# A change to a kernel

A Trainium2 kernel in Tile for eight cores. Each change is traced through the code before it is run; then its result is given, and at the end why.

## The inputs

From the reference program:

~~~python
D_MODEL = 1024
BATCH = 1
SEQ = 128
DEPTH = 1
DEC_BATCH = 1
DEC_SEQ = 128
PAST_LEN = 128
GRID_W = 64
D_MIX = D_MODEL
CONV_CH = D_MIX // 2
RWKV_DIM = D_MIX - CONV_CH
HEAD_DIM = 64
RWKV_HEADS = RWKV_DIM // HEAD_DIM
CONV_WIDTH = 31
DECAY_LORA = 64
ICLR_LORA = 64
GATE_LORA = 128
N_EXPERTS = 32
TOP_K = 4
D_FF = D_MODEL
SWIGLU_LIMIT = 7.0
SWIGLU_ALPHA = 1.702
ROUTE_BLOCK = 128
RMS_EPS = 1e-6
LN_EPS = 1e-5
GN_EPS = 64e-5
N_MOD = 6
IN_COLS = 2 * CONV_CH + 3 * RWKV_DIM
kernel_name = 'hybrid_conv_rwkv7_moe_diffusion_step'
~~~

The reference program's inputs, by name, type and shape, before any split over the cores:

~~~text
x_prompt: bfloat16 [1, 128, 1024]
x_sample: bfloat16 [1, 128, 1024]
state_wkv_fwd: bfloat16 [1, 1, 8, 64, 64]
state_wkv_bwd: bfloat16 [1, 1, 8, 64, 64]
c: bfloat16 [1, 1024]
c_ctx: bfloat16 [1024]
ada_w: bfloat16 [1, 1024, 6144]
ada_b: bfloat16 [1, 6144]
pre_mix_g: bfloat16 [1, 1024]
post_mix_g: bfloat16 [1, 1024]
pre_ffn_g: bfloat16 [1, 1024]
post_ffn_g: bfloat16 [1, 1024]
w_in: bfloat16 [1, 1024, 2560]
w_out: bfloat16 [1, 1024, 1024]
conv_w: bfloat16 [1, 31, 512]
conv_b: bfloat16 [1, 512]
conv_ln_g: bfloat16 [1, 512]
conv_ln_b: bfloat16 [1, 512]
rw_w0: bfloat16 [1, 2, 512]
rw_w1: bfloat16 [1, 2, 1024, 64]
rw_w2: bfloat16 [1, 2, 64, 512]
rw_a0: bfloat16 [1, 2, 512]
rw_a1: bfloat16 [1, 2, 1024, 64]
rw_a2: bfloat16 [1, 2, 64, 512]
rw_g1: bfloat16 [1, 1024, 128]
rw_g2: bfloat16 [1, 128, 512]
rw_k_k: bfloat16 [1, 512]
rw_k_a: bfloat16 [1, 512]
rw_r_k: bfloat16 [1, 8, 64]
rw_gn_g: bfloat16 [1, 512]
rw_gn_b: bfloat16 [1, 512]
router_w: bfloat16 [1, 1024, 32]
router_b: bfloat16 [1, 32]
w_gu: bfloat16 [1, 32, 1024, 2048]
b_gu: bfloat16 [1, 32, 2048]
w_down: bfloat16 [1, 32, 1024, 1024]
b_down: bfloat16 [1, 32, 1024]
~~~

## The kernel

This version passes the check below. Parts that the changes do not touch are left out, as marked.

~~~python
import numpy as np
import ml_dtypes
import concourse.bass as bass
import concourse.tile as tile
from concourse import mybir
F32 = mybir.dt.float32
BF = mybir.dt.bfloat16
AF = mybir.ActivationFunctionType
OP = mybir.AluOpType
ALL = ("core_a", "core_b", "hbm")
GROUPS = [list(range(8))]
CAP = 96
NPASS = (256 + CAP - 1) // CAP
DECAY = float(np.exp(-0.5))
def input_shard_spec():
    return {
        "state_wkv_fwd": (None, None, ALL, None, None),
        "state_wkv_bwd": (None, None, ALL, None, None),
        "conv_w": (None, None, ALL),
        "conv_b": (None, ALL),
        "rw_w0": (None, None, ALL),
        "rw_w2": (None, None, None, ALL),
        "rw_a0": (None, None, ALL),
        "rw_a2": (None, None, None, ALL),
        "rw_g2": (None, None, ALL),
        "rw_k_k": (None, ALL),
        "rw_k_a": (None, ALL),
        "rw_r_k": (None, ALL, None),
        "rw_gn_g": (None, ALL),
        "rw_gn_b": (None, ALL),
        "w_gu": (None, ALL, None, None),
        "b_gu": (None, ALL, None),
        "w_down": (None, ALL, None, None),
        "b_down": (None, ALL, None),
    }
def kernel(tc, ins, outs):
    nc = tc.nc
    V, S, G, T = nc.vector, nc.scalar, nc.gpsimd, nc.tensor
    nc.scalar.preload_act_table_set("natural_log_exp_and_others")
    p = np.arange(128)
    ident = (p[:, None] == p[None, :])
    u_s, u_i = p[:, None] < p[None, :], p[:, None] <= p[None, :]
    l_s, l_i = p[:, None] > p[None, :], p[:, None] >= p[None, :]
# ... lines 44 to 51 left out
    parts = [("ident", ident), ("us", u_s), ("ui", u_i), ("ls", l_s), ("li", l_i), ("id64", id64),
             ("sel0", sel0), ("sel1", sel1), ("hb", hb), ("bo64", bo64), ("iota", iota), ("cols", cols)]
# ... lines 54 to 65 left out
    P = pe.__enter__()
    gu_t = [P.tile([128, 8, 2048], BF, name=f"gu{e}") for e in range(2)]
    dn_t = [P.tile([128, 8, 1024], BF, name=f"dn{e}") for e in range(2)]
    cst = P.tile([128, ncst], BF, name="cst")
    pay = P.tile([32, 1024], BF, name="pay")
    payg = P.tile([32, 32], BF, name="payg")
    allpay = P.tile([128, 2, 1024], BF, name="allpay")
    allg = P.tile([128, 2, 32], BF, name="allg")
    x1r = P.tile([64, 512], F32, name="x1r")
    ggr = P.tile([64, 512], F32, name="ggr")
    identf = P.tile([128, 128], F32, name="identf")
    onesf = P.tile([128, 128], F32, name="onesf")
    meanf = P.tile([128, 128], F32, name="meanf")
    hbf = P.tile([128, 64], F32, name="hbf")
    bgT = P.tile([128, 64], F32, name="bgT")
    bdn = P.tile([4, 1024], BF, name="bdn")
    epst = P.tile([128, 4], F32, name="epst")
    def C(n):
        return cst[:, off[n][0]:off[n][1]]
# ... lines 85 to 89 left out
    W = tp.__enter__()
    psp = tc.psum_pool(name="psA", bufs=8)
    PS = psp.__enter__()
    cnt = [0]
    def after(a, b, sync=True):
        tc.add_manual_dep(a.ins, b.ins.name, mybir.DependencyInfo(
            mybir.DependencyClass.Sync if sync else mybir.DependencyClass.NoSync, mybir.DependencyReason.DATA), reason="order")
    def ps(shape, dt=F32):
        cnt[0] += 1
        return PS.tile(shape, dt, name=f"ps{cnt[0]}", tag="ps", bufs=6)
    def px(shape, dt=F32):
        cnt[0] += 1
        return PS.tile(shape, dt, name=f"px{cnt[0]}", tag="px", bufs=2)
    def w(name, shape, dt=F32, **k):
        return W.tile(shape, dt, name=name, **k)
    def vec(name, tag):
        return W.tile([128, 256], F32, name=name, tag=tag)
# ... lines 107 to 109 left out
    wts = P.tile([128, 8, 704], BF, name="wts", tag="g2a")
    lora = wts[:, :, 0:384].rearrange("p k (i n) -> p k i n", i=3)
    wpr = wts[:, :, 384:704].rearrange("p k (i n) -> p k i n", i=5)
    early = P.tile([128, 8192], BF, name="early", tag="g2b")
    xr_t = early[:, 0:2048].rearrange("p (q n) -> p q n", q=2)
    adaA = early[:, 2048:4096].rearrange("p (k n) -> p k n", k=8)
    adaB = early[:, 4096:8192].rearrange("p (k n) -> p k n", k=8)
    crow = w("crow", [16, 128], BF)
    rowsA = w("rowsA", [56, 128], BF)
    R_KK, R_KA, R_W0, R_A0, R_RK, R_CB, R_CW, R_POST, R_FFN, R_PFF, R_LG, R_LB = 0, 1, 2, 3, 4, 5, 6, 37, 45, 53, 61, 69
    NR1, NR2 = 37, 77
    rows = w("rows", [NR2, 128], BF)
    rows2 = w("rows2", [40, 128], BF)
# ... lines 123 to 128 left out
    bgr = w("bgr", [64, 128], BF)
    xo = w("xo", [32, 1024], BF)
# ... lines 131 to 142 left out
    def wload(sl):
        dma(out=wpr[:, :, sl, :], in_=win_v[:, :, sl, bass.ds(pid_sp * 64, 64)])
    def dup(ap):
        return ap.unsqueeze(1).broadcast_to([ap.shape[0], 2, 64])
    def row2(r, n=1):
        return rows[r:r + n, :].rearrange("r (h c) -> r h c", h=2)
# ... lines 149 to 166 left out
    def load_gu(e, t, ks=range(8), k0=0, cols=1024):
        return [dma(out=t[:, k - k0, c:c + cols], in_=ins["w_gu"][0, e, k * 128:(k + 1) * 128, c:c + cols])
                for k in ks for c in range(0, 2048, cols)]
    def load_dn(e, t, cols=1024):
        return [dma(out=t[:, k, c:c + cols], in_=ins["w_down"][0, e, k * 128:(k + 1) * 128, c:c + cols])
                for k in range(8) for c in range(0, 1024, cols)]
# ... lines 173 to 190 left out
    V.tensor_copy(identf[:], C("ident"))
# ... lines 192 to 203 left out
    V.tensor_tensor(cs[:, :, 2:4], cTv, cs[:, :, 0:2], OP.subtract)
    def mods(ada, nj, name):
        pm = px([128, nj, 4])
        for j in range(nj):
            for k in range(8):
                T.matmul(pm[:, j, :], ada[:, k, j * 128:(j + 1) * 128], cs[:, k, :], start=(k == 0), stop=(k == 7))
        mo = w(name, [128, nj, 2])
        t = w(name + "t", [128, nj, 2])
        S.copy(t[:], pm[:, :, 0:2])
        V.tensor_tensor(mo[:], t[:], pm[:, :, 2:4], OP.add)
        return mo
    def gather(dst, src, pattern, stream):
        with tc.collective(replica_groups=GROUPS, shared_outs=[dst], sems=1, stream=stream) as cc:
            (recv,) = cc.sems
            cc.remote_dma_broadcast_einops(dst, src, remote_sem=recv, repeat=pattern)
            cc.wait_inc(recv, 16, acquire=[dst])
    def a2a(dst, src, pattern, stream):
        with tc.collective(replica_groups=GROUPS, shared_outs=[dst], sems=1, stream=stream) as cc:
            (recv,) = cc.sems
            cc.remote_dma_broadcast_einops(dst, src, remote_sem=recv, rearrange=pattern)
            cc.wait_inc(recv, 16, acquire=[dst])
# ... lines 225 to 229 left out
    fvA = w("fvA", [128, 56])
# ... lines 231 to 246 left out
            V.tensor_scalar(dg[:, a, q, :], C("ident"), rsp[:, a, q:q + 1], None, OP.mult)
# ... lines 248 to 270 left out
    fv = w("fv", [128, NR2])
    fvc = V.tensor_copy(fv[:, 0:NR1], prow2[:])
    after(fvc, last_ht, False)
    def col(r):
        return fv[:, r:r + 1]
# ... lines 276 to 304 left out
    cdg = w("cdg", [128, 31, 64], BF)
# ... lines 306 to 310 left out
    def proj_multi(lhss):
        pp = [ps([128, 256]) for _ in lhss]
        for k in range(8):
            for a in range(2):
                for i, lhs in enumerate(lhss):
                    T.matmul(pp[i][:], lhs(k), hT[:, a, k, :], start=(k == 0 and a == 0), stop=(k == 7 and a == 1))
        return pp
# ... lines 318 to 329 left out
    T.matmul(p_a[:], w2f[:, 1, :], ta[:], start=True, stop=True)
    def sigmoid(out, in_, nbias, tmp=None):
        t = out if tmp is None else tmp
        if nbias is None:
            S.activation(t, in_, AF.Exp, scale=-1.0)
        else:
            S.activation(t, in_, AF.Exp, scale=-1.0, bias=nbias)
        S.activation(t, t, AF.Ln, bias=1.0)
        S.activation(out, t, AF.Exp, scale=-1.0)
    lw = vec("lw", "vC")
    sigmoid(lw[:], p_w[:], nw0a0[:, 0:1])
    V.tensor_scalar(lw[:], lw[:], -DECAY, None, OP.mult)
    av = vec("av", "vD")
    sigmoid(av[:], p_a[:], nw0a0[:, 1:2])
    kf = vec("kf", "vE")
    S.copy(kf[0:64, :], p_rk[64:128, :])
    V.tensor_copy(kf[64:128, :], p_rk[64:128, :])
    rf = vec("rf", "vF")
    S.copy(rf[64:128, :], p_rk[0:64, :])
    V.tensor_copy(rf[0:64, :], p_rk[0:64, :])
    kk = vec("kk", "vG")
    V.tensor_scalar(kk[:], kf[:], col(R_KK), None, OP.mult)
    kk2 = vec("kk2", "vH")
    V.tensor_tensor(kk2[:], kk[:], kk[:], OP.mult)
    p_kn = ps([128, 256])
    T.matmul(p_kn[:], bo64f[:], kk2[:], start=True, stop=True)
    V.tensor_scalar(kk2[:], p_kn[:], 1e-24, None, OP.max)
    S.activation(kk2[:], kk2[:], AF.Ln)
    S.activation(kk2[:], kk2[:], AF.Exp, scale=-0.5)
    V.tensor_tensor(kk[:], kk[:], kk2[:], OP.mult)
    p_v = ps([128, 2, 64])
# ... lines 361 to 363 left out
                T.matmul(p_v[:, q, :], hT[:, a, k, q * 128:(q + 1) * 128], wpr[:, k, 4, :],
                         start=(k == 0 and a == 0), stop=(k == 7 and a == 1))
    vt = w("vt", [128, 2, 64])
    S.copy(vt[:], p_v[:])
    (p_c,) = proj_multi([lambda k: wts[:, k, 384:384 + 128]])
    (p_g,) = proj_multi([lambda k: lora[:, k, 2, :]])
    mB = mods(adaB, 4, "mB")
    mgr = w("mgr", [128, 8, 8])
    gather(mgr[:], mB[:].rearrange("p j s -> p (j s)"), "R p f -> S p R f", "b")
    p_xo = px([128, 8, 32], BF)
    for c in range(8):
        T.transpose(p_xo[:, c, :], xo[:, c * 128:(c + 1) * 128], C("ident")[0:32, 0:32])
    xoT = W.tile([128, 8, 2, 16], F32, name="xoT", tag="vG")
    V.tensor_copy(xoT[:].rearrange("p c q t -> p c (q t)"), p_xo[:])
    p_bg = px([128, 64], BF)
    T.transpose(p_bg[:], bgr[:], C("ident")[0:64, 0:64])
    V.tensor_copy(bgT[:], p_bg[:])
    prow3 = px([128, 40], BF)
    T.transpose(prow3[:], rows2[:], C("ident")[0:40, 0:40])
    V.tensor_copy(fv[:, NR1:NR2], prow3[:])
    mg = w("mg", [128, 4, 8, 2])
    V.tensor_tensor(mg[:].rearrange("p j c s -> p (j c) s"), mgr[:].rearrange("p r (m s) -> p (r m) s", m=4),
                    fvA[:, 16:48].unsqueeze(2).broadcast_to([128, 32, 2]), OP.add)
    def fcol(r):
        return fv[:, r:r + 8].unsqueeze(2).broadcast_to([128, 8, 2])
    gg1 = w("gg1", [128, 8, 2])
    V.tensor_tensor(gg1[:], mg[:, 0], fcol(R_POST), OP.mult)
    gs2 = w("gs2", [128, 8, 2])
    V.scalar_tensor_tensor(gs2[:], mg[:, 2], 1.0, fcol(R_FFN), OP.add, OP.mult)
    gg2 = w("gg2", [128, 8, 2])
    V.tensor_tensor(gg2[:], mg[:, 3], fcol(R_PFF), OP.mult)
    cl = vec("cl", "vA")
    ones1 = onesf[:]
    for q in range(2):
        qs = slice(q * 128, (q + 1) * 128)
        V.tensor_tensor_scan(cl[:, qs], ones1, lw[:, qs], 0.0, OP.mult, OP.add)
    tot = cl[:].rearrange("p (q t) -> p q t", q=2)[:, :, 127]
    nht = w("nht", [128, 2])
    V.tensor_scalar(nht[:], tot, -0.5, None, OP.mult)
    eh = w("eh", [128, 2])
    S.activation(eh[:], nht[:], AF.Exp, scale=-1.0)
    Y = vec("Y", "vI")
    for q in range(2):
        qs = slice(q * 128, (q + 1) * 128)
        V.tensor_scalar(Y[:, qs], cl[:, qs], nht[:, q:q + 1], sgn[:, 0:1], OP.add, OP.mult)
    gm = vec("gm", "vH")
    em = vec("em", "vB")
    V.scalar_tensor_tensor(gm[:], lw[:], sgn[:, 1:2], Y[:], OP.mult, OP.add)
    V.scalar_tensor_tensor(em[:], lw[:], sgn[:, 2:3], Y[:], OP.mult, OP.add)
    eG = gm
    eN = vec("eN", "vA")
    eE = em
    S.activation(eE[:], em[:], AF.Exp)
    S.activation(eN[:], gm[:], AF.Exp, scale=-1.0)
    S.activation(eG[:], gm[:], AF.Exp)
    kd = vec("kd", "vK")
    V.tensor_scalar(kd[:], av[:], col(R_KA), omka[:], OP.mult, OP.add)
    V.tensor_tensor(kd[:], kd[:], kf[:], OP.mult)
    ar = w("ar", [128, 2, 2, 128], tag="arT")
    def q3(t):
        return t[:].rearrange("p (q t) -> p q t", q=2)
    V.scalar_tensor_tensor(ar[:, :, 0, :], q3(kk), -1.0, q3(eE), OP.mult, OP.mult)
    bt = vec("bt", "vL")
# ... lines 427 to 440 left out
    s0s = w("s0s", [128, 64])
# ... lines 442 to 447 left out
    wo = P.tile([128, 8, 1024], BF, name="wo", tag="g2a")
# ... lines 449 to 453 left out
    load_gu(1, gu_t[1], cols=512)
    def bR(ap, n=8):
        return ap.unsqueeze(1).broadcast_to([ap.shape[0], n, ap.shape[1]])
    MT = w("MTt", [128, 2, 2, 2, 2, 128], tag="MT")
    slv = w("slvt", [128, 2048], tag="slv")
    TX = slv[:, 0:1024].rearrange("p (q a d x n) -> p q a d x n", q=2, a=2, d=2, x=2)
    PP = slv[:, 1024:1536].rearrange("p (q a d n) -> p q a d n", q=2, a=2, d=2)
    PD = slv[:, 1536:1792].rearrange("p (q d n) -> p q d n", q=2, d=2)
    Z = slv[:, 1792:2048].rearrange("p (q d n) -> p q d n", q=2, d=2)
    hb_ = [slice(0, 64), slice(64, 128)]
    for d in range(2):
        hs = hb_[d]
# ... lines 466 to 469 left out
        for q in range(2):
            for h in range(2):
                T.matmul(pA[hb_[h], q], ar[hs, q, 0, hb_[h]], bt[hs, q * 128 + h * 64:q * 128 + h * 64 + 64], start=True, stop=True)
        V.tensor_tensor(PD[:, :, d, :], pA[:], mdiag[:, d].unsqueeze(1).broadcast_to([128, 2, 64]), OP.mult)
        for q in range(2):
            V.tensor_tensor(MT[:, d, 0, q], pb[:, q], maskb[:, d], OP.mult)
# ... lines 476 to 482 left out
    for q in range(2):
        pz = ps([128, 2, 64])
        for d in range(2):
            if q == 1:
                T.matmul(pz[:, d], ar[:, 1, 0, :], s0b[:, d, :], start=True, stop=False)
            T.matmul(pz[:, d], MT[:, d, 1, q, 0, :], vt[:, q, :], start=(q == 0), stop=True)
        S.copy(Z[:, q], pz[:])
    for i in range(6):
        for q in range(2):
            a0, a1 = i % 2, (i + 1) % 2
            pb = [ps([128, 2, 3, 64]) for _ in range(2)]
            for d in range(2):
                for h in range(2):
                    r = hb_[h]
                    Pi = PD[r, q, d, :] if i == 0 else PP[r, q, a0, d, :]
                    Ti = MT[r, d, 0, q, 0, hb_[h]] if i == 0 else TX[r, q, a0, d, 0, :]
                    if i == 0:
                        T.matmul(pb[h][r, d, 0, :], Pi, Ti, start=True, stop=True)
                    elif i < 4:
                        T.matmul(pb[h][r, d, 0:2, :].rearrange("p x n -> p (x n)"), Pi, TX[r, q, a0, d].rearrange("p x n -> p (x n)"), start=True, stop=True)
                    else:
                        T.matmul(pb[h][r, d, 1, :], Pi, TX[r, q, a0, d, 1, :], start=True, stop=True)
                    if i < 5:
                        T.matmul(pb[h][r, d, 2, :], Ti, Pi, start=True, stop=True)
            for h in range(2):
                r = hb_[h]
                if i < 4:
                    S.copy(TX[r, q, a1, :, 0, :], pb[h][r, :, 0, :])
                if i < 5:
                    if h:
                        S.copy(PP[r, q, a1], pb[h][r, :, 2, :])
                    else:
                        V.tensor_copy(PP[r, q, a1], pb[h][r, :, 2, :])
                if i == 0:
                    for d in range(2):
                        V.tensor_tensor(TX[r, q, a1, d, 1, :], MT[r, d, 0, q, 0, hb_[h]], id64f[r], OP.add)
                else:
                    V.tensor_tensor(TX[r, q, a1, :, 1, :], pb[h][r, :, 1, :], TX[r, q, a0, :, 1, :], OP.add)
    U = w("U", [128, 2, 2, 64])
    def half(d, src, first):
        h = d if first else 1 - d
        r = hb_[h]
        pu = ps([128, 2, 64])
        for q in range(2):
            T.matmul(pu[r, q], TX[r, q, 0, d, 1, :], src[r, q, d, :], start=True, stop=True)
        if d:
            S.copy(U[r, :, d, :], pu[r])
        else:
            V.tensor_copy(U[r, :, d, :], pu[r])
    for d in range(2):
# ... lines 533 to 535 left out
        pu = ps([128, 2, 64])
        for q in range(2):
            T.matmul(pu[r1, q], MT[r0, d, 0, q, 0, r1], U[r0, q, d, :], start=True, stop=True)
        V.tensor_tensor(Z[r1, :, d, :], Z[r1, :, d, :], pu[r1], OP.add)
    for d in range(2):
        half(d, Z, False)
    pcs = W.tile([64, 256], F32, name="pcs", tag="vN")
    S.copy(pcs[:], p_c[0:64, :])
    sgt = W.tile([64, 256], F32, name="sgt", tag="vP")
    sigmoid(sgt[:], p_c[64:128, :], None, sgt[:])
    uf = W.tile([64, 256], F32, name="uf", tag="vO")
    G.tensor_tensor(uf[:], pcs[:], sgt[:], OP.mult)
    up = w("up", [128, 4, 94], BF)
    G.memset(up[:], 0.0)
    def parts(r):
        return ((up[r, 0, 15:94], uf[:, 0:79]), (up[r, 1, 0:79], uf[:, 49:128]),
                (up[r, 2:4, 15:79], uf[:, 128:256].rearrange("p (s t) -> p s t", s=2)))
    for (hi, u), (lo, _) in zip(parts(slice(0, 64)), parts(slice(64, 128))):
        S.copy(hi, u)
        G.tensor_tensor(lo, u, hi, OP.subtract)
    sg = vec("sg", "vQ")
    sigmoid(sg[:], p_g[:], None)
    p_gt = px([128, 2, 64])
    for q in range(2):
        T.matmul(p_gt[:, q, :], sg[:, q * 128:(q + 1) * 128], g2f[:], start=True, stop=True)
    gg = w("gg", [128, 2, 64])
    gb = w("gb", [128, 2, 64])
    V.tensor_tensor(gg[:], p_gt[:], gnr[:, 0, :].unsqueeze(1).broadcast_to([128, 2, 64]), OP.mult)
    for q in range(2):
        V.scalar_tensor_tensor(gb[:, q, :], vt[:, q, :], bc[:, q:q + 1], gnr[:, 1, :], OP.mult, OP.add)
    V.tensor_tensor(gb[:], gb[:], p_gt[:], OP.mult)
    p_cv = px([128, 4, 64])
    for tp_ in range(31):
        cs_ = slice((tp_ % 2) * 64, (tp_ % 2) * 64 + 64)
        T.matmul(p_cv[cs_], cdg[:, tp_, :], up[:, :, tp_:tp_ + 64], start=(tp_ < 2), stop=(tp_ >= 29))
    cvs = W.tile([64, 8, 2, 16], F32, name="cvs", tag="vB")
    cvo = W.tile([64, 256], F32, name="cvo", tag="vC")
    S.activation(cvo[:], p_cv[64:128].rearrange("p a b -> p (a b)"), AF.Identity, bias=fv[0:64, R_CB:R_CB + 1])
    def qst(ap):
        return ap.rearrange("p (q s t) -> p s q t", q=2, s=8)
    V.tensor_tensor(cvs[:], qst(p_cv[0:64].rearrange("p a b -> p (a b)")), qst(cvo[:]), OP.add)
    cve = w("cve", [64, 8, 32])
    a2a(cve[:], cvs[:].rearrange("p s q t -> p (s q t)"), "R p (S t) -> S p R t", "c")
    po_pre = w("po_pre", [128, 2, 64])
    p_pre = px([128, 2, 64])
    for q in range(2):
        T.matmul(p_pre[:, q], MT[:, 0, 1, q, 1, :], vt[:, q, :], start=True, stop=False)
        T.matmul(p_pre[:, q], MT[:, 1, 1, q, 1, :], vt[:, q, :], start=False, stop=(q == 0))
        if q == 1:
            T.matmul(p_pre[:, q], ar[:, 1, 1, :], s0s[:], start=False, stop=True)
    S.copy(po_pre[:], p_pre[:])
    p_u = ps([128, 2, 64])
    for q in range(2):
        for d in range(2):
            T.matmul(p_u[:, q], MT[:, d, 0, q, 1, :], U[:, q, d, :], start=(d == 0), stop=(d == 1))
    po = w("po", [128, 2, 64])
    V.tensor_tensor(po[:], p_u[:], po_pre[:], OP.add)
    bns = w("bns", [128, 2, 6])
    mv = w("mv", [128, 2, 2])
    for q in range(2):
        V.bn_stats(bns[:, q, :], po[:, q, :])
        V.bn_aggr(mv[:, q, :], bns[:, q, :])
    grs = w("grs", [128, 2])
    S.activation(grs[:], mv[:, :, 1], AF.Ln, bias=epst[:, 2:3])
    S.activation(grs[:], grs[:], AF.Exp, scale=-0.5)
    on = w("on", [128, 2, 64])
    for q in range(2):
        V.tensor_scalar(on[:, q, :], po[:, q, :], mv[:, q, 0:1], grs[:, q:q + 1], OP.subtract, OP.mult)
    V.tensor_tensor(on[:], on[:], gg[:], OP.mult)
    V.tensor_tensor(on[:], on[:], gb[:], OP.add)
    rwe = w("rwe", [128, 128])
    a2a(rwe[:], on[:].rearrange("p q i -> p (q i)"), "R (S t) f -> S (R t) f", "r")
    mix_in = w("mix_in", [128, 2, 8, 32], BF)
    st = w("st", [64, 2, 32])
    csq = W.tile([64, 8, 32], F32, name="csq", tag="vD")
    G.tensor_tensor(csq[:], cve[:], cve[:], OP.mult)
    V.tensor_reduce(st[:, 0, :], cve[:].rearrange("p r t -> p t r"), mybir.AxisListType.X, OP.add)
    V.tensor_reduce(st[:, 1, :], csq[:].rearrange("p r t -> p t r"), mybir.AxisListType.X, OP.add)
    p_st = px([64, 64])
    T.matmul(p_st[:], onesf[0:64, 0:64], st[:].rearrange("p a t -> p (a t)"), start=True, stop=True)
    mu = w("mu", [64, 32])
    V.tensor_scalar(mu[:], p_st[:, 0:32], 1.0 / 512, None, OP.mult)
    mu2 = w("mu2", [64, 32])
    V.tensor_tensor(mu2[:], mu[:], mu[:], OP.mult)
    V.scalar_tensor_tensor(mu2[:], p_st[:, 32:64], 1.0 / 512, mu2[:], OP.mult, OP.subtract)
    V.tensor_scalar(mu2[:], mu2[:], 0.0, None, OP.max)
    S.activation(mu2[:], mu2[:], AF.Ln, bias=epst[0:64, 1:2])
    S.activation(mu2[:], mu2[:], AF.Exp, scale=-0.5)
    G.tensor_tensor(cve[:], cve[:], bR(mu[:]), OP.subtract)
    G.tensor_tensor(cve[:], cve[:], bR(mu2[:]), OP.mult)
    G.tensor_tensor(cve[:], cve[:], fv[0:64, R_LG:R_LG + 8].unsqueeze(2).broadcast_to([64, 8, 32]), OP.mult)
    G.tensor_tensor(cve[:], cve[:], fv[0:64, R_LB:R_LB + 8].unsqueeze(2).broadcast_to([64, 8, 32]), OP.add)
    sigmoid(csq[:], cve[:], None)
    G.tensor_tensor(cve[:], cve[:], csq[:], OP.mult)
    S.copy(mix_in[0:64, 0], cve[:])
    G.tensor_tensor(mix_in[0:64, 1], cve[:], mix_in[0:64, 0], OP.subtract)
    p_ot = ps([128, 128])
    tr_ot = T.transpose(p_ot[:], rwe[:], identf[:])
    after(load_dn(1, dn_t[1])[0], tr_ot)
    for q in range(2):
        src = p_ot[q * 64:(q + 1) * 64, :].rearrange("p (r t) -> p r t", r=8)
        S.copy(mix_in[64:128, 0, :, q * 16:(q + 1) * 16], src)
        V.tensor_tensor(mix_in[64:128, 1, :, q * 16:(q + 1) * 16], src, mix_in[64:128, 0, :, q * 16:(q + 1) * 16], OP.subtract)
    gu2b = P.tile([128, 4, 2048], BF, name="gu2b", tag="g2b")
    load_gu(2, gu2b, range(4, 8), 4, cols=512)
    p_mx = ps([128, 8, 32])
    for m in range(8):
        for r in range(8):
            for a in range(2):
                T.matmul(p_mx[:, m, :], wo[:, r, m * 128:(m + 1) * 128], mix_in[:, a, r, :],
                         start=(r == 0 and a == 0), stop=(r == 7 and a == 1))
    def rms_bcast(src, name):
        sq = w(name + "sq", [128, 8, 32], tag="vA")
        S.activation(sq[:], src, AF.Square)
        s1 = w(name + "s1", [128, 32])
        V.tensor_reduce(s1[:], sq[:].rearrange("p c t -> p t c"), mybir.AxisListType.X, OP.add)
        pq = ps([128, 32])
        T.matmul(pq[:], meanf[:], s1[:], start=True, stop=True)
        rs = w(name + "rs", [128, 32])
        S.activation(rs[:], pq[:], AF.Ln, bias=epst[:, 0:1])
        S.activation(rs[:], rs[:], AF.Exp, scale=-0.5)
        return rs
    def b16(ap):
        return ap.unsqueeze(3).broadcast_to([128, 8, 2, 16])
    def cqt(ap):
        return ap.rearrange("p c (q t) -> p c q t", q=2)
    x1 = W.tile([128, 8, 2, 16], F32, name="x1", tag="vH")
    x1f = x1[:].rearrange("p c q t -> p c (q t)")
    V.tensor_tensor(x1[:], cqt(p_mx[:]), b16(gg1[:]), OP.mult)
    rs1 = rms_bcast(p_mx[:], "r1")
    V.tensor_tensor(x1f, x1f, bR(rs1[:]), OP.mult)
    V.tensor_tensor(x1[:], x1[:], xoT[:], OP.add)
    h2 = w("h2", [128, 8, 2, 16], tag="vB")
    h2f = h2[:].rearrange("p c q t -> p c (q t)")
    V.tensor_tensor(h2[:], x1[:], b16(gs2[:]), OP.mult)
# ... lines 671 to 687 left out
    nm = w("nm", [32, 1])
# ... lines 689 to 727 left out
    sfg = P.tile([64, 8, 128], BF, name="sfg")
# ... lines 729 to 731 left out
    xp = tc.sbuf_pool(name="exp", bufs=1, reuse_waits="tile")
    X = xp.__enter__()
    dn_t.append(X.tile([128, 8, 1024], BF, name="dn2"))
    py_p = tc.psum_pool(name="psY", bufs=1)
    PY = py_p.__enter__()
    pw_p = tc.psum_pool(name="psW", bufs=4)
    PW = pw_p.__enter__()
    def pw(shape, dt=F32):
        cnt[0] += 1
        return PW.tile(shape, dt, name=f"pw{cnt[0]}", tag="pw")
    y = [[PY.tile([128, 512], F32, name=f"y{q}{h}") for h in range(2)] for q in range(2)]
    gown = X.tile([128, 2, 4], F32, name="gown")
    gall = allg
    gcp = V.tensor_copy(gown[:], gall[:, :, bass.ds(pid_v * 4, 4)])
    gu2a = P.tile([128, 4, 2048], BF, name="gu2a", tag="g2a")
# ... lines 747 to 749 left out
    sel = X.tile([128, 2, 4], BF, name="sel")
    V.tensor_scalar(sel[:], gown[:], 0.0, None, OP.is_gt)
    selc = X.tile([128, 2, 4], F32, name="selc")
    V.tensor_copy(selc[:], sel[:])
    onesb = X.tile([128, 128], BF, name="onesb")
    V.memset(onesb[:], 1.0)
    p_rk2 = pw([128, 3, 4])
    T.matmul(p_rk2[:, 0, :], C("us"), sel[:, 0, :], start=True, stop=True)
    T.matmul(p_rk2[:, 1, :], onesb[:], sel[:, 0, :], start=True, stop=False)
    T.matmul(p_rk2[:, 1, :], C("us"), sel[:, 1, :], start=False, stop=True)
    T.matmul(p_rk2[:, 2, :], onesb[:], sel[:, 0, :], start=True, stop=False)
    T.matmul(p_rk2[:, 2, :], onesb[:], sel[:, 1, :], start=False, stop=True)
    rk = X.tile([128, 3, 4], F32, name="rk")
    V.tensor_copy(rk[:], p_rk2[:])
    def select(j, Pt, e, val):
        for q in range(2):
            r = rk[:, q, e]
            if j:
                rt = X.tile([128, 1], F32, name=f"rt{j}", tag="rt", bufs=2)
                V.tensor_scalar(rt[:], r, float(j * CAP), None, OP.subtract)
                r = rt[:]
            V.tensor_scalar(Pt[:, q, :], C("iota")[:, 0:CAP], r, val[:, q, e], OP.is_equal, OP.mult)
    def gather_tokens(Pt, xge):
        for hh in range(2):
            pg = pw([128, 4, CAP])
            for c in range(4):
                cc_ = (hh * 4 + c) * 128
                for q in range(2):
                    T.matmul(pg[:, c, :], allpay[:, q, cc_:cc_ + 128], Pt[:, q, :], start=(q == 0), stop=(q == 1))
            if hh:
                V.tensor_copy(xge[:, 4:8, :], pg[:])
            else:
                S.copy(xge[:, 0:4, :], pg[:])
    def scatter_mat(Pt, pgte):
        p_pt = pw([CAP, 2, 128], BF)
        for q in range(2):
            T.transpose(p_pt[:, q, :], Pt[:, q, :], C("ident"))
        S.copy(pgte, p_pt[:])
    sig = []
    def expert(gu, dn, xge, Pt, pgte, bias, last, nm, mid=None):
        act = X.tile([128, 8, CAP], BF, name=f"act{nm}", tag="act", bufs=2)
        for hf in range(2):
            pgl = [pw([128, 4, CAP]) for _ in range(2)]
            for gl in range(2):
                for mi in range(4):
                    m = gl * 8 + hf * 4 + mi
                    for k in range(8):
                        T.matmul(pgl[gl][:, mi, :], gu(k, m), xge[:, k, :], start=(k == 0), stop=(k == 7))
            g = X.tile([128, 4, CAP], BF, name=f"g{nm}{hf}", tag="g", bufs=2)
            l = X.tile([128, 4, CAP], BF, name=f"l{nm}{hf}", tag="l", bufs=2)
            sgm = X.tile([128, 4, CAP], BF, name=f"sgm{nm}{hf}", tag="sgm", bufs=2)
            V.tensor_tensor(g[:], pgl[0][:], bias(0, hf), OP.add)
            V.tensor_scalar(g[:], g[:], 7.0, None, OP.min)
            sig.append(S.activation(sgm[:], g[:], AF.Sigmoid, scale=1.702))
            V.tensor_tensor(l[:], pgl[1][:], bias(1, hf), OP.add)
            V.tensor_scalar(l[:], l[:], 7.0, -7.0, OP.min, OP.max)
            V.scalar_tensor_tensor(l[:], l[:], 1.0, g[:], OP.add, OP.mult)
            V.tensor_tensor(act[:, hf * 4:hf * 4 + 4, :], l[:], sgm[:], OP.mult)
        if mid is not None:
            mid()
        scatter_mat(Pt, pgte)
        oe = X.tile([CAP, 1024], BF, name=f"oe{nm}", tag="oe", bufs=2)
        for h in range(2):
            pd = pw([CAP, 512])
            for k in range(8):
                T.matmul(pd[:], act[:, k, :], dn[:, k, h * 512:(h + 1) * 512], start=(k == 0), stop=(k == 7))
            if h:
                V.tensor_copy(oe[:, 512:1024], pd[:])
            else:
                S.copy(oe[:, 0:512], pd[:])
        for h in range(2):
            for q in range(2):
                T.matmul(y[q][h][:], pgte[:, q, :], oe[:, h * 512:(h + 1) * 512], start=False, stop=last)
    def slab(t):
        return lambda k, m: t[:, k, m * 128:(m + 1) * 128]
    gu_f = [slab(gu_t[0]), slab(gu_t[1]),
            lambda k, m: (gu2a if k < 4 else gu2b)[:, k % 4, m * 128:(m + 1) * 128], slab(gu_t[0])]
    dn_t.append(dn_t[0])
    Pm = X.tile([128, 4, 2, CAP], BF, name="Pm")
    Pg = X.tile([128, 4, 2, CAP], BF, name="Pg")
    xg = X.tile([128, 4, 8, CAP], BF, name="xg", tag="xg")
    pgt = X.tile([CAP, 4, 2, 128], BF, name="pgt")
    def one(t):
        return t.rearrange("p q (e o) -> p q e o", o=1)
    def bias_of(bt_, e0):
        def f(gl, hf):
            c0 = e0 + gl * 8 + hf * 4
            return bt_[:, c0:c0 + 4].unsqueeze(2).broadcast_to([128, 4, CAP])
        return f
    select(0, Pm[:, 0], slice(0, 1), selc)
    gather_tokens(Pm[:, 0], xg[:, 0])
    def between(e):
        if e < 3:
            select(0, Pm[:, e + 1], slice(e + 1, e + 2), selc)
            gather_tokens(Pm[:, e + 1], xg[:, e + 1])
        select(0, Pg[:, e], slice(e, e + 1), gown)
        if e == 0:
            gob = X.tile([128, 2, 4], BF, name="gob")
            V.tensor_copy(gob[:], gown[:])
            p_go = pw([4, 2, 128], BF)
            for q in range(2):
                T.transpose(p_go[:, q, :], gob[:, q, :], C("ident"))
            goT = X.tile([4, 2, 128], BF, name="goT")
            S.copy(goT[:], p_go[:])
            for q in range(2):
                for h in range(2):
                    T.matmul(y[q][h][:], goT[:, q, :], bdn[:, h * 512:(h + 1) * 512], start=True, stop=False)
    for e in range(4):
        if e == 3:
            load_gu(3, gu_t[0])
            load_dn(3, dn_t[0])
        expert(gu_f[e], dn_t[e], xg[:, e], Pg[:, e], pgt[:, e], bias_of(bgT, e * 16), e == 3, f"{e}", lambda: between(e))
    after(S.preload_act_table_set("natural_log_exp_and_others"), sig[-1], False)
    sel32 = X.tile([128, 2, 32], BF, name="sel32")
    V.tensor_scalar(sel32[:], allg[:], 0.0, None, OP.is_gt)
    p_cn = pw([128, 32])
    for q in range(2):
        T.matmul(p_cn[:], onesb[:], sel32[:, q, :], start=(q == 0), stop=(q == 1))
    ovs = X.tile([128, 1], F32, name="ovs")
    V.tensor_reduce(ovs[:], p_cn[:], mybir.AxisListType.X, OP.max)
    V.tensor_scalar(ovs[:], ovs[:], float(CAP), 0.0, OP.subtract, OP.max)
    ovi = X.tile([128, 1], mybir.dt.int32, name="ovi")
    V.tensor_copy(ovi[:], ovs[:])
    def combine(nm):
        yb = X.tile([128, 2, 1024], BF, name="yb" + nm, tag="yb")
        yr = X.tile([128, 2, 1024], BF, name="yr" + nm, tag="yr")
        for h in range(2):
            V.tensor_copy(yb[:, h, 0:512], y[0][h][:])
            S.copy(yb[:, h, 512:1024], y[1][h][:])
            a2a(yr[:, h, :], yb[:, h, :], "R (S t) f -> S (R t) f", f"y{h}" + nm)
        p_y = pw([64, 512])
        for h in range(2):
            for q in range(2):
                T.matmul(p_y[q * 32:q * 32 + 32, :], C(f"sel{h}"), yr[:, h, q * 512:(q + 1) * 512], start=(h == 0), stop=(h == 1))
        ysq = X.tile([64, 512], BF, name="ysq" + nm, tag="ysq")
        sy = X.tile([64, 1], F32, name="sy" + nm, tag="sy")
        S.activation(ysq[:], p_y[:], AF.Square, accum_out=sy[:])
        fo = X.tile([64, 512], F32, name="fo" + nm, tag="fo")
        V.tensor_tensor(fo[:], p_y[:], ggr[:], OP.mult)
        p_sy = pw([64, 1])
        T.matmul(p_sy[:], hbf[0:64, :], sy[:], start=True, stop=True)
        S.activation(sy[:], p_sy[:], AF.Ln, scale=1.0 / 1024, bias=epst[0:64, 0:1])
        S.activation(sy[:], sy[:], AF.Exp, scale=-0.5)
        fob = X.tile([64, 512], BF, name="fob" + nm, tag="fob")
        V.scalar_tensor_tensor(fob[:], fo[:], sy[:], x1r[:], OP.mult, OP.add)
        fg = X.tile([64, 8, 512], BF, name="fg" + nm, tag="xg")
        gather(fg[:], fob[:], "R p f -> S p R f", "f" + nm)
        for q in range(2):
            eng = nc.sync if q else nc.scalar
            for h in range(2):
                g0 = q * 32 + h * 16
                eng.dma_start(out=outs[q][0].rearrange("(r t) d -> t r d", t=16)[:, :, h * 512:(h + 1) * 512], in_=fg[g0:g0 + 16, :, :])
    combine("")
    for d in range(2):
        dma(out=outs[2 + d][0, 0].rearrange("h i j -> i h j"), in_=sfg[:, :, d * 64:(d + 1) * 64])
    nov = nc.values_load(ovi[0:1, 0:1], min_val=0, max_val=1024)
    with tc.If(nov > 0):
        xg2 = X.tile([128, 8, CAP], BF, name="xg2")
        pgt2 = X.tile([CAP, 2, 128], BF, name="pgt2")
        Pm2 = X.tile([128, 2, CAP], BF, name="Pm2")
        bg2 = X.tile([128, 16], F32, name="bg2")
        with tc.For_i(0, 4) as ei:
            gsl = ins["w_gu"][0, bass.ds(ei, 1)].rearrange("e (k p) n -> p (e k) n", p=128)
            dsl = ins["w_down"][0, bass.ds(ei, 1)].rearrange("e (k p) n -> p (e k) n", p=128)
            for k in range(8):
                dma(out=gu_t[0][:, k, :], in_=gsl[:, k, :])
                dma(out=dn_t[0][:, k, :], in_=dsl[:, k, :])
            V.tensor_copy(bg2[:], bgT[:, bass.ds(ei * 16, 16)])
            for j in range(1, NPASS):
                select(j, Pm2, bass.ds(ei, 1), selc)
                gather_tokens(Pm2, xg2)
                select(j, Pm2, bass.ds(ei, 1), gown)
                expert(slab(gu_t[0]), dn_t[0], xg2, Pm2, pgt2[:], bias_of(bg2, 0), True, f"o{j}")
        combine("2")
    for c_ in (pw_p, py_p, xp, pe):
        c_.__exit__(None, None, None)
~~~

## The check

Each version is built for the chip and then run in the instruction-level simulator with its race detector on. The run must end, and the outputs must be finite and agree with the reference within bounds. A version can fail by a data race, a semaphore race, a deadlock, NaN or inf, wrong values, a read of memory that it has not written, or a refusal by the build. The simulator fills memory that was never written with NaN and refuses most reads of bytes that still belong to an earlier tile. Tile gives a tile its slot at its first write; tiles of one tag take their slots in the order in which the code first writes them, while other ready work may be reordered; a deadlock over slots is found when the kernel is built. The race detector takes semaphore waits and drains, with what follows from them, as order. Queue order serves between TensorE's matmuls and transposes, except in the row-tile case below; on another engine it does not order a compute instruction's write after an earlier compute instruction's read, whatever the distance. It also counts as data races, when nothing orders them, two engines on one PSUM bank and 32-partition quadrant, reads included; two matmuls from different row tiles of one tiling mode into one bank and quadrant; and two Pool instructions in which different Q7 cores both read or both write the same 16 partitions, the cores being counted from each operand's start partition. A wait on an engine's compute instruction covers its earlier compute instructions. Most reads of SBUF or PSUM bytes last written under another tensor's name are refused, padding included.

## Change 1, to the kernel above

~~~diff
--- before.py
+++ after.py
@@ -367,31 +367,20 @@
     S.copy(vt[:], p_v[:])
     (p_c,) = proj_multi([lambda k: wts[:, k, 384:384 + 128]])
     (p_g,) = proj_multi([lambda k: lora[:, k, 2, :]])
-    mB = mods(adaB, 4, "mB")
-    mgr = w("mgr", [128, 8, 8])
-    gather(mgr[:], mB[:].rearrange("p j s -> p (j s)"), "R p f -> S p R f", "b")
-    p_xo = px([128, 8, 32], BF)
-    for c in range(8):
-        T.transpose(p_xo[:, c, :], xo[:, c * 128:(c + 1) * 128], C("ident")[0:32, 0:32])
-    xoT = W.tile([128, 8, 2, 16], F32, name="xoT", tag="vG")
-    V.tensor_copy(xoT[:].rearrange("p c q t -> p c (q t)"), p_xo[:])
-    p_bg = px([128, 64], BF)
-    T.transpose(p_bg[:], bgr[:], C("ident")[0:64, 0:64])
-    V.tensor_copy(bgT[:], p_bg[:])
-    prow3 = px([128, 40], BF)
-    T.transpose(prow3[:], rows2[:], C("ident")[0:40, 0:40])
-    V.tensor_copy(fv[:, NR1:NR2], prow3[:])
-    mg = w("mg", [128, 4, 8, 2])
-    V.tensor_tensor(mg[:].rearrange("p j c s -> p (j c) s"), mgr[:].rearrange("p r (m s) -> p (r m) s", m=4),
-                    fvA[:, 16:48].unsqueeze(2).broadcast_to([128, 32, 2]), OP.add)
-    def fcol(r):
-        return fv[:, r:r + 8].unsqueeze(2).broadcast_to([128, 8, 2])
-    gg1 = w("gg1", [128, 8, 2])
-    V.tensor_tensor(gg1[:], mg[:, 0], fcol(R_POST), OP.mult)
-    gs2 = w("gs2", [128, 8, 2])
-    V.scalar_tensor_tensor(gs2[:], mg[:, 2], 1.0, fcol(R_FFN), OP.add, OP.mult)
-    gg2 = w("gg2", [128, 8, 2])
-    V.tensor_tensor(gg2[:], mg[:, 3], fcol(R_PFF), OP.mult)
+    pcs = W.tile([64, 256], F32, name="pcs", tag="vN")
+    S.copy(pcs[:], p_c[0:64, :])
+    sgt = W.tile([64, 256], F32, name="sgt", tag="vP")
+    sigmoid(sgt[:], p_c[64:128, :], None, sgt[:])
+    uf = W.tile([64, 256], F32, name="uf", tag="vO")
+    G.tensor_tensor(uf[:], pcs[:], sgt[:], OP.mult)
+    up = w("up", [128, 4, 94], BF)
+    G.memset(up[:], 0.0)
+    def parts(r):
+        return ((up[r, 0, 15:94], uf[:, 0:79]), (up[r, 1, 0:79], uf[:, 49:128]),
+                (up[r, 2:4, 15:79], uf[:, 128:256].rearrange("p (s t) -> p s t", s=2)))
+    for (hi, u), (lo, _) in zip(parts(slice(0, 64)), parts(slice(64, 128))):
+        S.copy(hi, u)
+        G.tensor_tensor(lo, u, hi, OP.subtract)
     cl = vec("cl", "vA")
     ones1 = onesf[:]
     for q in range(2):
@@ -487,6 +476,43 @@
                 T.matmul(pz[:, d], ar[:, 1, 0, :], s0b[:, d, :], start=True, stop=False)
             T.matmul(pz[:, d], MT[:, d, 1, q, 0, :], vt[:, q, :], start=(q == 0), stop=True)
         S.copy(Z[:, q], pz[:])
+    p_cv = px([128, 4, 64])
+    for tp_ in range(31):
+        cs_ = slice((tp_ % 2) * 64, (tp_ % 2) * 64 + 64)
+        T.matmul(p_cv[cs_], cdg[:, tp_, :], up[:, :, tp_:tp_ + 64], start=(tp_ < 2), stop=(tp_ >= 29))
+    cvs = W.tile([64, 8, 2, 16], F32, name="cvs", tag="vB")
+    cvo = W.tile([64, 256], F32, name="cvo", tag="vC")
+    S.activation(cvo[:], p_cv[64:128].rearrange("p a b -> p (a b)"), AF.Identity, bias=fv[0:64, R_CB:R_CB + 1])
+    def qst(ap):
+        return ap.rearrange("p (q s t) -> p s q t", q=2, s=8)
+    V.tensor_tensor(cvs[:], qst(p_cv[0:64].rearrange("p a b -> p (a b)")), qst(cvo[:]), OP.add)
+    cve = w("cve", [64, 8, 32])
+    a2a(cve[:], cvs[:].rearrange("p s q t -> p (s q t)"), "R p (S t) -> S p R t", "c")
+    mB = mods(adaB, 4, "mB")
+    mgr = w("mgr", [128, 8, 8])
+    gather(mgr[:], mB[:].rearrange("p j s -> p (j s)"), "R p f -> S p R f", "b")
+    p_xo = px([128, 8, 32], BF)
+    for c in range(8):
+        T.transpose(p_xo[:, c, :], xo[:, c * 128:(c + 1) * 128], C("ident")[0:32, 0:32])
+    xoT = W.tile([128, 8, 2, 16], F32, name="xoT", tag="vG")
+    V.tensor_copy(xoT[:].rearrange("p c q t -> p c (q t)"), p_xo[:])
+    p_bg = px([128, 64], BF)
+    T.transpose(p_bg[:], bgr[:], C("ident")[0:64, 0:64])
+    V.tensor_copy(bgT[:], p_bg[:])
+    prow3 = px([128, 40], BF)
+    T.transpose(prow3[:], rows2[:], C("ident")[0:40, 0:40])
+    V.tensor_copy(fv[:, NR1:NR2], prow3[:])
+    mg = w("mg", [128, 4, 8, 2])
+    V.tensor_tensor(mg[:].rearrange("p j c s -> p (j c) s"), mgr[:].rearrange("p r (m s) -> p (r m) s", m=4),
+                    fvA[:, 16:48].unsqueeze(2).broadcast_to([128, 32, 2]), OP.add)
+    def fcol(r):
+        return fv[:, r:r + 8].unsqueeze(2).broadcast_to([128, 8, 2])
+    gg1 = w("gg1", [128, 8, 2])
+    V.tensor_tensor(gg1[:], mg[:, 0], fcol(R_POST), OP.mult)
+    gs2 = w("gs2", [128, 8, 2])
+    V.scalar_tensor_tensor(gs2[:], mg[:, 2], 1.0, fcol(R_FFN), OP.add, OP.mult)
+    gg2 = w("gg2", [128, 8, 2])
+    V.tensor_tensor(gg2[:], mg[:, 3], fcol(R_PFF), OP.mult)
     for i in range(6):
         for q in range(2):
             a0, a1 = i % 2, (i + 1) % 2
@@ -539,20 +565,6 @@
         V.tensor_tensor(Z[r1, :, d, :], Z[r1, :, d, :], pu[r1], OP.add)
     for d in range(2):
         half(d, Z, False)
-    pcs = W.tile([64, 256], F32, name="pcs", tag="vN")
-    S.copy(pcs[:], p_c[0:64, :])
-    sgt = W.tile([64, 256], F32, name="sgt", tag="vP")
-    sigmoid(sgt[:], p_c[64:128, :], None, sgt[:])
-    uf = W.tile([64, 256], F32, name="uf", tag="vO")
-    G.tensor_tensor(uf[:], pcs[:], sgt[:], OP.mult)
-    up = w("up", [128, 4, 94], BF)
-    G.memset(up[:], 0.0)
-    def parts(r):
-        return ((up[r, 0, 15:94], uf[:, 0:79]), (up[r, 1, 0:79], uf[:, 49:128]),
-                (up[r, 2:4, 15:79], uf[:, 128:256].rearrange("p (s t) -> p s t", s=2)))
-    for (hi, u), (lo, _) in zip(parts(slice(0, 64)), parts(slice(64, 128))):
-        S.copy(hi, u)
-        G.tensor_tensor(lo, u, hi, OP.subtract)
     sg = vec("sg", "vQ")
     sigmoid(sg[:], p_g[:], None)
     p_gt = px([128, 2, 64])
@@ -564,55 +576,13 @@
     for q in range(2):
         V.scalar_tensor_tensor(gb[:, q, :], vt[:, q, :], bc[:, q:q + 1], gnr[:, 1, :], OP.mult, OP.add)
     V.tensor_tensor(gb[:], gb[:], p_gt[:], OP.mult)
-    p_cv = px([128, 4, 64])
-    for tp_ in range(31):
-        cs_ = slice((tp_ % 2) * 64, (tp_ % 2) * 64 + 64)
-        T.matmul(p_cv[cs_], cdg[:, tp_, :], up[:, :, tp_:tp_ + 64], start=(tp_ < 2), stop=(tp_ >= 29))
-    cvs = W.tile([64, 8, 2, 16], F32, name="cvs", tag="vB")
-    cvo = W.tile([64, 256], F32, name="cvo", tag="vC")
-    S.activation(cvo[:], p_cv[64:128].rearrange("p a b -> p (a b)"), AF.Identity, bias=fv[0:64, R_CB:R_CB + 1])
-    def qst(ap):
-        return ap.rearrange("p (q s t) -> p s q t", q=2, s=8)
-    V.tensor_tensor(cvs[:], qst(p_cv[0:64].rearrange("p a b -> p (a b)")), qst(cvo[:]), OP.add)
-    cve = w("cve", [64, 8, 32])
-    a2a(cve[:], cvs[:].rearrange("p s q t -> p (s q t)"), "R p (S t) -> S p R t", "c")
-    po_pre = w("po_pre", [128, 2, 64])
-    p_pre = px([128, 2, 64])
-    for q in range(2):
-        T.matmul(p_pre[:, q], MT[:, 0, 1, q, 1, :], vt[:, q, :], start=True, stop=False)
-        T.matmul(p_pre[:, q], MT[:, 1, 1, q, 1, :], vt[:, q, :], start=False, stop=(q == 0))
-        if q == 1:
-            T.matmul(p_pre[:, q], ar[:, 1, 1, :], s0s[:], start=False, stop=True)
-    S.copy(po_pre[:], p_pre[:])
-    p_u = ps([128, 2, 64])
-    for q in range(2):
-        for d in range(2):
-            T.matmul(p_u[:, q], MT[:, d, 0, q, 1, :], U[:, q, d, :], start=(d == 0), stop=(d == 1))
-    po = w("po", [128, 2, 64])
-    V.tensor_tensor(po[:], p_u[:], po_pre[:], OP.add)
-    bns = w("bns", [128, 2, 6])
-    mv = w("mv", [128, 2, 2])
-    for q in range(2):
-        V.bn_stats(bns[:, q, :], po[:, q, :])
-        V.bn_aggr(mv[:, q, :], bns[:, q, :])
-    grs = w("grs", [128, 2])
-    S.activation(grs[:], mv[:, :, 1], AF.Ln, bias=epst[:, 2:3])
-    S.activation(grs[:], grs[:], AF.Exp, scale=-0.5)
-    on = w("on", [128, 2, 64])
-    for q in range(2):
-        V.tensor_scalar(on[:, q, :], po[:, q, :], mv[:, q, 0:1], grs[:, q:q + 1], OP.subtract, OP.mult)
-    V.tensor_tensor(on[:], on[:], gg[:], OP.mult)
-    V.tensor_tensor(on[:], on[:], gb[:], OP.add)
-    rwe = w("rwe", [128, 128])
-    a2a(rwe[:], on[:].rearrange("p q i -> p (q i)"), "R (S t) f -> S (R t) f", "r")
     mix_in = w("mix_in", [128, 2, 8, 32], BF)
-    st = w("st", [64, 2, 32])
     csq = W.tile([64, 8, 32], F32, name="csq", tag="vD")
     G.tensor_tensor(csq[:], cve[:], cve[:], OP.mult)
-    V.tensor_reduce(st[:, 0, :], cve[:].rearrange("p r t -> p t r"), mybir.AxisListType.X, OP.add)
-    V.tensor_reduce(st[:, 1, :], csq[:].rearrange("p r t -> p t r"), mybir.AxisListType.X, OP.add)
     p_st = px([64, 64])
-    T.matmul(p_st[:], onesf[0:64, 0:64], st[:].rearrange("p a t -> p (a t)"), start=True, stop=True)
+    for i, t in ((0, cve), (1, csq)):
+        for r in range(8):
+            T.matmul(p_st[:, i * 32:i * 32 + 32], onesf[0:64, 0:64], t[:, r, :], start=(r == 0), stop=(r == 7))
     mu = w("mu", [64, 32])
     V.tensor_scalar(mu[:], p_st[:, 0:32], 1.0 / 512, None, OP.mult)
     mu2 = w("mu2", [64, 32])
@@ -629,12 +599,41 @@
     G.tensor_tensor(cve[:], cve[:], csq[:], OP.mult)
     S.copy(mix_in[0:64, 0], cve[:])
     G.tensor_tensor(mix_in[0:64, 1], cve[:], mix_in[0:64, 0], OP.subtract)
+    po_pre = w("po_pre", [128, 2, 64])
+    p_pre = px([128, 2, 64])
+    for q in range(2):
+        T.matmul(p_pre[:, q], MT[:, 0, 1, q, 1, :], vt[:, q, :], start=True, stop=False)
+        T.matmul(p_pre[:, q], MT[:, 1, 1, q, 1, :], vt[:, q, :], start=False, stop=(q == 0))
+        if q == 1:
+            T.matmul(p_pre[:, q], ar[:, 1, 1, :], s0s[:], start=False, stop=True)
+    S.copy(po_pre[:], p_pre[:])
+    p_u = ps([128, 2, 64])
+    for q in range(2):
+        for d in range(2):
+            T.matmul(p_u[:, q], MT[:, d, 0, q, 1, :], U[:, q, d, :], start=(d == 0), stop=(d == 1))
+    po = w("po", [128, 2, 64])
+    V.tensor_tensor(po[:], p_u[:], po_pre[:], OP.add)
+    bns = w("bns", [128, 2, 6])
+    mv = w("mv", [128, 2, 2])
+    for q in range(2):
+        V.bn_stats(bns[:, q, :], po[:, q, :])
+        V.bn_aggr(mv[:, q, :], bns[:, q, :])
+    grs = w("grs", [128, 2])
+    S.activation(grs[:], mv[:, :, 1], AF.Ln, bias=epst[:, 2:3])
+    S.activation(grs[:], grs[:], AF.Exp, scale=-0.5)
+    on = w("on", [128, 2, 64])
+    for q in range(2):
+        V.scalar_tensor_tensor(on[:, q, :], po[:, q, :], mv[:, q, 0:1], gg[:, q, :], OP.subtract, OP.mult)
+    for q in range(2):
+        V.scalar_tensor_tensor(on[:, q, :], on[:, q, :], grs[:, q:q + 1], gb[:, q, :], OP.mult, OP.add)
+    rwe = w("rwe", [128, 128])
+    a2a(rwe[:], on[:].rearrange("p q i -> p (q i)"), "R (S t) f -> S (R t) f", "r")
     p_ot = ps([128, 128])
     tr_ot = T.transpose(p_ot[:], rwe[:], identf[:])
     after(load_dn(1, dn_t[1])[0], tr_ot)
     for q in range(2):
         src = p_ot[q * 64:(q + 1) * 64, :].rearrange("p (r t) -> p r t", r=8)
-        S.copy(mix_in[64:128, 0, :, q * 16:(q + 1) * 16], src)
+        (V.tensor_copy if q else S.copy)(mix_in[64:128, 0, :, q * 16:(q + 1) * 16], src)
         V.tensor_tensor(mix_in[64:128, 1, :, q * 16:(q + 1) * 16], src, mix_in[64:128, 0, :, q * 16:(q + 1) * 16], OP.subtract)
     gu2b = P.tile([128, 4, 2048], BF, name="gu2b", tag="g2b")
     load_gu(2, gu2b, range(4, 8), 4, cols=512)
@@ -786,7 +785,7 @@
             T.transpose(p_pt[:, q, :], Pt[:, q, :], C("ident"))
         S.copy(pgte, p_pt[:])
     sig = []
-    def expert(gu, dn, xge, Pt, pgte, bias, last, nm, mid=None):
+    def expert(gu, dn, xge, Pt, pgte, bias, last, nm, mid=None, acc=None):
         act = X.tile([128, 8, CAP], BF, name=f"act{nm}", tag="act", bufs=2)
         for hf in range(2):
             pgl = [pw([128, 4, CAP]) for _ in range(2)]
@@ -819,7 +818,9 @@
                 S.copy(oe[:, 0:512], pd[:])
         for h in range(2):
             for q in range(2):
-                T.matmul(y[q][h][:], pgte[:, q, :], oe[:, h * 512:(h + 1) * 512], start=False, stop=last)
+                T.matmul(y[q][h][:], pgte[:, q, :], oe[:, h * 512:(h + 1) * 512], start=(acc is not None), stop=last)
+                if acc is not None:
+                    V.tensor_tensor(acc[:, q, h, :], acc[:, q, h, :], y[q][h][:], OP.add)
     def slab(t):
         return lambda k, m: t[:, k, m * 128:(m + 1) * 128]
     gu_f = [slab(gu_t[0]), slab(gu_t[1]),
@@ -870,12 +871,12 @@
     V.tensor_scalar(ovs[:], ovs[:], float(CAP), 0.0, OP.subtract, OP.max)
     ovi = X.tile([128, 1], mybir.dt.int32, name="ovi")
     V.tensor_copy(ovi[:], ovs[:])
-    def combine(nm):
+    def combine(nm, ysrc):
         yb = X.tile([128, 2, 1024], BF, name="yb" + nm, tag="yb")
         yr = X.tile([128, 2, 1024], BF, name="yr" + nm, tag="yr")
         for h in range(2):
-            V.tensor_copy(yb[:, h, 0:512], y[0][h][:])
-            S.copy(yb[:, h, 512:1024], y[1][h][:])
+            V.tensor_copy(yb[:, h, 0:512], ysrc(0, h))
+            S.copy(yb[:, h, 512:1024], ysrc(1, h))
             a2a(yr[:, h, :], yb[:, h, :], "R (S t) f -> S (R t) f", f"y{h}" + nm)
         p_y = pw([64, 512])
         for h in range(2):
@@ -899,7 +900,7 @@
             for h in range(2):
                 g0 = q * 32 + h * 16
                 eng.dma_start(out=outs[q][0].rearrange("(r t) d -> t r d", t=16)[:, :, h * 512:(h + 1) * 512], in_=fg[g0:g0 + 16, :, :])
-    combine("")
+    combine("", lambda q, h: y[q][h][:])
     for d in range(2):
         dma(out=outs[2 + d][0, 0].rearrange("h i j -> i h j"), in_=sfg[:, :, d * 64:(d + 1) * 64])
     nov = nc.values_load(ovi[0:1, 0:1], min_val=0, max_val=1024)
@@ -908,6 +909,10 @@
         pgt2 = X.tile([CAP, 2, 128], BF, name="pgt2")
         Pm2 = X.tile([128, 2, CAP], BF, name="Pm2")
         bg2 = X.tile([128, 16], F32, name="bg2")
+        yacc = X.tile([128, 2, 2, 512], F32, name="yacc")
+        for q in range(2):
+            for h in range(2):
+                V.tensor_copy(yacc[:, q, h, :], y[q][h][:])
         with tc.For_i(0, 4) as ei:
             gsl = ins["w_gu"][0, bass.ds(ei, 1)].rearrange("e (k p) n -> p (e k) n", p=128)
             dsl = ins["w_down"][0, bass.ds(ei, 1)].rearrange("e (k p) n -> p (e k) n", p=128)
@@ -919,7 +924,7 @@
                 select(j, Pm2, bass.ds(ei, 1), selc)
                 gather_tokens(Pm2, xg2)
                 select(j, Pm2, bass.ds(ei, 1), gown)
-                expert(slab(gu_t[0]), dn_t[0], xg2, Pm2, pgt2[:], bias_of(bg2, 0), True, f"o{j}")
-        combine("2")
+                expert(slab(gu_t[0]), dn_t[0], xg2, Pm2, pgt2[:], bias_of(bg2, 0), True, f"o{j}", acc=yacc)
+        combine("2", lambda q, h: yacc[:, q, h, :])
     for c_ in (pw_p, py_p, xp, pe):
         c_.__exit__(None, None, None)
~~~

### Trace

1. The hunks, in the diff's order.
 - Hunk 1: the `mB`/`mgr`/`p_xo`/`p_bg`/`prow3`/`mg`/`gg1`/`gs2`/`gg2` block leaves its place. `pcs` (tag vN), `sgt` (vP), `uf` (vO) and `up` move there, with Pool writes.
 - Hunk 2: `p_cv` (px), `cvs` (vB), `cvo` (vC), `cve` with the `a2a` on stream "c", and then the hunk 1 block, now stand before the six-trip solve.
 - Hunks 3 and 4: the old places are emptied. `st` and its two reduces go, and `p_st` takes 16 matmuls. The `po_pre` to `rwe` block moves behind the conv normalisation. `on` takes four `scalar_tensor_tensor`. For q=1 the copy into `mix_in` goes to VectorE.
 - Hunks 5 and 6: `expert` gains `acc`, and with it `start=True` and a VectorE add into `acc`.
 - Hunks 7 and 8: `combine` takes `ysrc`.
 - Hunks 9 and 10: the `If` gains `yacc`, [128, 2, 2, 512] fp32 in pool X, four copies that fill it, and its use in the loop.

2. Names and sources for hunk 1. `sigmoid` is defined before `lw`, so the moved call finds it. `pcs` and `sgt` read `p_c`, which `proj_multi` has just written. `up` is zeroed by `G.memset(up[:], 0.0)` on all 94 columns before the conv windows read `tp_:tp_+64` (0..63 first, 15..78 in the middle, 30..93 last). Every byte read is written under its own name.

3. Do the Pool writes collide across Q7 cores? `G.tensor_tensor(lo, u, hi, OP.subtract)` writes partitions 64-127 with cores counted from 0, while the memset wrote them with cores 4-7. `S.copy(hi, u)` waits for the memset, and `lo` reads `hi`, so the wait reaches `lo`. The three `lo` writes use the same cores among themselves. The printed Pool work after them runs on partitions 0-63 with cores 0-3. Lines 427 to 440 and others are left out; whether they hold a 128-partition Pool instruction cannot be read. No printed line collides.

4. In the printed lines vB runs `em`, `cvs`, `h2` and vC runs `lw`, `cvo`, in the same order as before. `kk` (vG) is last read in `ar` in the printed code, now ahead of `xoT`, which only eases that slot. `adaB` lies in `early` (tag g2b), and the next g2b tile, `gu2b`, is still written after `mods(adaB, 4, "mB")`. The conv bias is column R_CB = 5, inside `fv[:, 0:NR1]` with NR1 = 37, so it does not need the later `prow3` copy. `R_LG` = 61 and `R_LB` = 69 are read after that copy in code order.

5. Could px starve, having two slots? The new printed order is `p_cv`, `pm`, `p_xo`, `p_bg`, `prow3`, `p_gt`, `p_st`, `p_pre`. Each is drained by copies or arithmetic that need no later px tile. `p_st` waits for `cve`, whose sends on every core need `p_cv` only, so no ring of waits forms. `p_c` now leaves its ps slot earlier. Streams "c", "b" and "r" are issued in one order on all cores.

6. `p_st`. For i=0, r=0 starts the group in columns 0-31 and r=7 ends it; then i=1 starts in columns 32-63. The second start clears the written-bits of the bank, and the Trainium skill's PSUM page says that it clears bits and not data, so a finished sum survives. All operands start at partition 0 with 64 rows, hence one row tile. Summing over r in PSUM and over partitions by ones equals the removed reduces plus one matmul. The Pool updates of `cve` come after these reads, and Tile tracks that dependency.

7. `on`. The first pair gives (po - mean)·gg and the second gives that times grs plus gb, the same algebra as before. Both use one [128,1] scalar and SBUF inputs that start at partition 0. The VectorE copy for q=1 reads `p_ot[64:128]` and writes bf16 to SBUF, which is legal; Tile orders it with the other reader of the bank.

8. Overflow arithmetic. Before the loop `yacc` receives the first totals of `y`. In each trip j=1 and j=2, `start=True, stop=True` makes `y[q][h]` one expert's contribution, and the add puts it into `acc[:, q, h, :]`. The add has one PSUM input, the other in SBUF. Each of the four `y` tiles is 512 fp32, one bank, so no start reaches a neighbour. The values hold. `combine("2", ...)` reads all of `yacc`.

9. Is there room for `yacc`? It takes 2·2·512·4 = 8192 bytes a partition in a pool with `bufs=1`, under a tag of its own. First P, per partition:
 - `gu_t` 65536, `dn_t` 32768, g2a 16384 (max of 11264, 16384, 16384), g2b 16384: 131072.
 - `pay` 2048, `payg` 64, `allpay` 4096, `allg` 128: 137408.
 - `x1r`, `ggr` 4096; `identf`, `onesf`, `meanf` 1536; `hbf`, `bgT` 512; `bdn` 2048; `epst` 16; `sfg` 2048: 147664.
 - `cst`: `ident` and four masks 640 columns, `id64` 64, two `sel` of 32, `hb` 64, `bo64` 128, `iota` at least 96. That is about 1056 columns or 2112 bytes, some widths being inferred from their uses. Sum about 149776.

10. Pool X before the change:
 - `dn2` 16384, `gown`/`sel`/`selc`/`rk`/`rt` 136, `onesb` 256: 16776.
 - `act` 3072; `g`, `l`, `sgm` 4608; `oe` 4096: 28552.
 - `Pm`, `Pg` 3072; tag xg 8192 because `fg` is 8·512·2; `pgt` 2048: 41864.
 - `gob`, `goT`, `sel32`, `ovs`, `ovi` 664: 42528.
 - `yb`, `yr` 8192; `ysq` 1024, `sy` 4, `fo` 2048, `fob` 1024: 54820.
 - `xg2` 1536, `pgt2` 512, `Pm2` 384, `bg2` 64: 57316.
 
 P and X make about 207092 bytes.

11. The limit. The Trainium skill's SBUF page gives 224 KiB active less 16 KiB of descriptor scratch, about 208 KiB or 212992 bytes. Before the change about 5900 bytes are free, which agrees with a build that passes. With `yacc` the sum is about 215284, some 2300 bytes over. Can a tag be shared to win it back? `yacc = X.tile([128, 2, 2, 512], F32, name="yacc")` names no tag, so it takes a slot of its own. P and X are open together until the last loop, `for c_ in (pw_p, py_p, xp, pe)`. Even with `cst` at zero the sum is 147664 + 57316 + 8192 = 213172, still above 212992. Small-tile padding and left-out P tiles only add.

12. Weighing. The reordering, the new `p_st`, `on` and the overflow sums close on printed lines; unseen Pool work leaves a small doubt about a race. The space for `yacc` does not close: the slots exceed the usable partition whichever way `cst` is sized, and this is met when pool X is laid out, before any run. The remaining doubt is whether the builder's limit is exactly the rounded 208 KiB. The forecast is a refusal by the build for lack of SBUF.

Verdict before the run: the build refuses it (chance of passing: 27 in 100).

### Result

The version was refused by the build.

~~~text
ValueError: Not enough space for pool "exp" with 64.15625 kb per partition, max_allocated=0 in MemoryType.SB. There was 61.46875 kb per partition left
Pool allocated at kernel.py:830
~~~

## Trying a fix

Step 11 found this: pool "exp" needs 64.15625 kb with 61.46875 kb left, 2.6875 kb short, against 8 kb for `yacc`. A repair must house `yacc` in an existing slot; tag xg already holds 8 kb for `fg`, idle between the two `combine` calls.

~~~diff
--- before.py
+++ after.py
@@ -910,5 +910,5 @@
         Pm2 = X.tile([128, 2, CAP], BF, name="Pm2")
         bg2 = X.tile([128, 16], F32, name="bg2")
-        yacc = X.tile([128, 2, 2, 512], F32, name="yacc")
+        yacc = X.tile([128, 2, 2, 512], F32, name="yacc", tag="xg")
         for q in range(2):
             for h in range(2):
~~~

`yacc` and `fg` both take 8192 bytes, so the pool falls to 56.15625 kb and fits. On tag xg the order is `xg`, `fg`, `yacc`, second `fg`; the last `yacc` reads fill `yb`, before the second gather, so no ring forms. The slot is now handed over inside the `If`, where the second `fg` was already placed. The larger risk is a fault in the moved convolution block, near left-out lines, which the refusal hid. Chance of passing: 80 in 100.

The patched version passed the check.

The patched version passed, so the pool fits with `yacc` on tag `xg`, and the check found no further fault in the moved code; it was not run on a chip. It cures the fault for the check and keeps the whole change. It gives up an overlap: the fill of `yacc` waits for the stores that read the first `fg`. The slot of `dn2`, 16384 bytes and last read by expert 2, is another place. The try's "must house `yacc` in an existing slot" is too strict: by the message, freeing 2752 bytes in the open pools would also have made room.

## Why change 1 failed

The rule comes from the build: every tag of a pool is laid out at its largest tile, once for each of its `bufs`, and the pool must fit beside those still open. Tiles of one tag take turns in a slot, while an untagged tile under its own name adds its full size, even if it is used only inside `If`. Before the change `xg2`, `pgt2`, `Pm2` and `bg2` already stood so in pool X, and 5440 bytes were still free; `yacc` asks for 8192 more.

On a chip. The build refuses this version, so no program exists and nothing reaches a chip.

The trace in hindsight. Steps 9 to 11 decided it.

Step 1 misnumbers from the fifth hunk of eleven on: the new place of the `po_pre` block, `on` and the `mix_in` copy are hunk 5, `expert` is hunks 6 and 7, `combine` is hunks 8 and 9, and "Hunks 9 and 10: the `If`" are hunks 10 and 11.

Step 11's "about 5900 bytes are free" is 5440 by the message, and "some 2300 bytes over" is 2752. Slot padding, which it left out of the sum, accounts for part of that. It asked whether a tag could be shared and answered only that the line names none; the patched version shows that tag `xg` could take the tile.

Step 9 guessed the widths in `cst` and left its part `cols` out. Step 3 rested on left-out lines. The patched version keeps that Pool code, so the simulator raises no race there. The message gives the space left and not the builder's limit, but it settles that the pool did not fit.

To carry over. When a change adds a tile under a new tag or name, or enlarges the largest tile of a tag, add up in bytes all the pools that are open together, round small tiles up to their padded slot, and compare the sum with the usable partition before looking at the reordering.
